# A change to a kernel

A Trainium2 kernel in Tile. Each change is traced through the code before it is run; then its result is given, and at the end why.

## The inputs

From the reference program:

~~~python
D_MODEL = 1024
BATCH = 1
SEQ = 512
DEPTH = 1
HEAD_DIM = 64
N_HEADS_A = 8
N_KV_A = 2
N_HEADS_B = 8
N_KV_B = 2
WIDTH_A = N_HEADS_A * HEAD_DIM
WIDTH_B = N_HEADS_B * HEAD_DIM
MIX_WIDTH = WIDTH_A + WIDTH_B
Q_BLOCK = 128
WINDOW = 128
GRID_W = 64
ROPE_THETA = 10000.0
EPS = 1e-6
D_FF = ((8 * D_MODEL + 3 * 256 - 1) // (3 * 256)) * 256
IN_COLS = (N_HEADS_A + 2 * N_KV_A + N_HEADS_B + 2 * N_KV_B) * HEAD_DIM
SPLITS = tuple(int(s) for s in np.cumsum([WIDTH_A, N_KV_A * HEAD_DIM, N_KV_A * HEAD_DIM,
                                           WIDTH_B, N_KV_B * HEAD_DIM])[:])
PLE_DIM = 256
D_POOL = D_MODEL // 2
POOL_WINDOWS = (2, 4, 8, 16)
N_POOL_GROUPS = len(POOL_WINDOWS)
POOL_GROUP_DIM = D_POOL // N_POOL_GROUPS
SB_HEADS = 8
SB_HEAD_DIM = 64
D_SB = SB_HEADS * SB_HEAD_DIM
D_FF_2 = ((8 * D_MODEL // 3 + 255) // 256) * 256
D_IN = D_POOL + 3 * D_SB + 2 * D_MODEL
RMS_EPS = 1e-6
_drawn_inputs = setup_inputs
def setup_inputs(seed=0):
    out = dict(first_inputs(seed))
    for name, value in second_inputs(seed + 1).items():
        if name != "x":
            out[name + "_2"] = value
    return out
def setup_inputs(seed=0):
    import zlib
    import numpy as np
    out = dict(_drawn_inputs(seed))
    spreads = {}
    factors = {'sink_b': 8.0,
     'norm_mix_2': 7.882,
     'pool_scale_2': 8.0,
     'norm_ffn_2': 19.236,
     'norm_ple_2': 64.0,
     'norm_final_2': 7.431,
     'p_2': 3.765,
     'w_ple_gate_2': 5.641,
     'w_ple_proj_2': 3.772}
    for name, (base, spread) in spreads.items():
        noise = np.random.default_rng([zlib.crc32(name.encode()), seed]).standard_normal(out[name].shape)
        drawn = base * np.exp(spread * noise) if base else spread * noise
        out[name] = __import__('jax').numpy.asarray(drawn.astype(out[name].dtype))
    for name, factor in factors.items():
        out[name] = (out[name] * factor).astype(out[name].dtype)
    return out
~~~

## The kernel

This version passes the check below. Parts that the changes do not touch are left out, as marked.

~~~python
from contextlib import ExitStack
import concourse.bass as bass
import concourse.tile as tile
from concourse import mybir
from concourse._compat import with_exitstack
from concourse.masks import make_identity
F32 = mybir.dt.float32
F32R = mybir.dt.float32r
BF16 = mybir.dt.bfloat16
I32 = mybir.dt.int32
AF = mybir.ActivationFunctionType
ALU = mybir.AluOpType
AX = mybir.AxisListType
PSUM = bass.MemoryType.PSUM
P = 128
S = 512
D = 1024
NT = S // P
NK = D // P
EPS = 1e-6
NEG = -1.0e38
U_BUFS = 21
PRIO_A = 500
PRIO_B = 100
PRIO_S = 500
PRIO_T = 300
PRIO_N = 300
NFIRST = 4
PRIO_O = 300
@with_exitstack
def transformer_pair(ctx: ExitStack, tc: tile.TileContext, A: dict, out: bass.AP, spill: dict):
    nc = tc.nc
    const = ctx.enter_context(tc.tile_pool(name="const", bufs=1))
    rawp = ctx.enter_context(tc.tile_pool(name="rawp", bufs=2))
    up = ctx.enter_context(tc.tile_pool(name="up", bufs=U_BUFS))
    sm = ctx.enter_context(tc.tile_pool(name="sm", bufs=6))
    wt1 = ctx.enter_context(tc.tile_pool(name="wt1", bufs=4))
    BANKS = dict(acc=3, f=2, av=1, tp=2)
    ps_pool = {k: ctx.enter_context(tc.tile_pool(name="ps_" + k, bufs=b, space=PSUM)) for k, b in BANKS.items()}
    block1 = ExitStack()
    xp, rowp = [block1.enter_context(tc.tile_pool(name=n, bufs=b, side="right", reuse_waits="tile"))
                for n, b in (("xp", NT), ("rowp", 2))]
    pl = {}
    phase_stack = [ExitStack()]
    def phase(**bufs):
        phase_stack[0].close()
        phase_stack[0] = ExitStack()
        pl.clear()
        pl["lo"] = nc.vector
        for k, b in bufs.items():
            pl[k] = phase_stack[0].enter_context(
                tc.tile_pool(name=nm(k), bufs=b, reuse_waits="tile"))
        pl["wts"] = [wt1] * 4 + [pl["wt"]] * bufs["wt"] if "wt" in pl else [wt1]
        cnt[2] = -1
    cnt = [0, 0, 0, 0]
    loads = []
    def nm(s):
        cnt[0] += 1
        return f"{s}_{cnt[0]}"
    def u_tile(shape, dt=F32):
        return up.tile(shape, dt, tag="u", name=nm("u"))
    def t_tile(shape, dt=F32):
        return pl["t"].tile(shape, dt, tag="t", name=nm("t"))
    def p_tile(shape, dt=F32):
        return pl["p"].tile(shape, dt, tag="p", name=nm("p"))
    def s_tile(n, tag, dt=F32, bufs=6):
        return sm.tile([P, n], dt, tag=tag, name=nm(tag), bufs=bufs)
    def ps_tile(tag):
        return ps_pool[tag].tile([P, 512], F32, tag=tag, name=nm(tag))
    def acc_tile():
        return ps_tile("acc")
    def any_tile():
        cnt[3] += 1
        return ps_tile(("acc", "f", "acc", "f", "acc", "av")[cnt[3] % 6])
    def tp_tile():
        return ps_tile("tp")
    def av_tile():
        return ps_tile("av")
    def const_in(name, shape, pool=None):
        t = (pool or const).tile(shape, F32, name=nm("c_" + name))
        nc.sync.dma_start(out=t, in_=A[name])
        return t
    def row_in(name):
        t = pl.get("row", rowp).tile([P, D], F32, tag="row", name=nm("row"))
        nc.sync.dma_start(out=t, in_=A[name].partition_broadcast(P))
        return t
    def queue_after(later, earlier):
        tc.add_manual_dep(later.ins, earlier.ins.name,
                          mybir.DependencyInfo(mybir.DependencyClass.NoSync, mybir.DependencyReason.DATA),
                          reason="order")
    def load_w(dram, n=1024, parts=1):
        raw = rawp.tile([P, 1024], F32, tag="raw", name=nm("raw"))
        pools = pl["wts"]
        cnt[2] += 1
        w = pools[cnt[2] % len(pools)].tile([P, 2, 1024], F32R, tag="wt", name=nm("wt"))
        for i in range(parts):
            c = slice(i * n // parts, (i + 1) * n // parts)
            loads.append(nc.sync.dma_start(out=raw[:, c], in_=dram[:, c] if parts > 1 else dram))
            nc.scalar.activation(w[:, 0, c], raw[:, c], AF.Copy)
            pl["lo"].tensor_tensor(w[:, 1, c], raw[:, c], w[:, 0, c].bitcast(F32), op=ALU.subtract)
        return w
    def mm3(ps, st, mv, first, last):
        nc.tensor.matmul(ps, lhsT=st[0], rhs=mv[0], start=first, stop=False)
        nc.tensor.matmul(ps, lhsT=st[0], rhs=mv[1], start=False, stop=False)
        nc.tensor.matmul(ps, lhsT=st[1], rhs=mv[0], start=False, stop=last)
    def rsqrt(ms, n, out_t=None, eps=EPS):
        a = s_tile(n, f"rs_a{n}")
        i = s_tile(n, f"rs_i{n}", I32)
        y = out_t if out_t is not None else s_tile(n, f"rs_y{n}")
        t = s_tile(n, f"rs_t{n}")
        nc.vector.tensor_scalar(a, ms, eps, 0.5, op0=ALU.add, op1=ALU.mult)
        nc.vector.tensor_scalar(i, a.bitcast(I32), 1, None, op0=ALU.logical_shift_right)
        nc.vector.tensor_scalar(
            y.bitcast(I32), i, -1.0, float(0x5F3759DF - (1 << 22) - (1 << 31)),
            op0=ALU.mult, op1=ALU.add)
        for _ in range(3):
            if n == 1:
                nc.vector.scalar_tensor_tensor(t, y, a[:, 0:1], y, op0=ALU.mult, op1=ALU.mult)
            else:
                nc.vector.tensor_tensor(t, y, y, op=ALU.mult)
                nc.vector.tensor_tensor(t, t, a, op=ALU.mult)
            nc.vector.scalar_tensor_tensor(y, t, 1.5, y, op0=ALU.subtract, op1=ALU.mult)
        return y
    def mean_square(x_ap):
        junk = (p_tile if "p" in pl else t_tile)([P, D], BF16)
        ms = s_tile(1, "ms")
        nc.scalar.activation(junk, x_ap, AF.Square, scale=1.0 / 32.0, accum_out=ms)
        return ms
    def transpose_tile(h_t, hT, tt):
        for kq in range(2):
            pt = tp_tile()
            for j in range(4):
                k = kq * 4 + j
                nc.tensor.transpose(pt[:, j * P:(j + 1) * P], h_t[:, k * P:(k + 1) * P], ident)
            split_many([(pt[:, j * P:(j + 1) * P], hT[kq * 4 + j][:, 0, tt * P:(tt + 1) * P],
                         hT[kq * 4 + j][:, 1, tt * P:(tt + 1) * P]) for j in range(4)])
    pending = []
    def flush():
        while pending:
            transpose_tile(*pending.pop(0))
    def new_hT():
        return [u_tile([P, 2, S], F32R) for _ in range(NK)]
    def tok(t, c0, c1):
        return (t[:, 0, c0:c1], t[:, 1, c0:c1])
    def wcols(w, c0, c1):
        return (w[:, 0, c0:c1], w[:, 1, c0:c1])
    def t_mm(ps, w, off, hT, c0, c1):
        n = len(hT)
        for k in range(n):
            mm3(ps[:, :c1 - c0], wcols(w, off + k * P, off + (k + 1) * P), tok(hT[k], c0, c1),
                k == 0, k == n - 1)
    def n_mm(ps, aT, ws, tt, c0=0, n=512):
        for k in range(len(aT)):
            c = (k % 2) * 512 + c0
            mm3(ps[:, :n], tok(aT[k], tt * P, (tt + 1) * P), wcols(ws[k // 2], c, c + n),
                k == 0, k == len(aT) - 1)
    def split_many(parts, scale=None):
        for src, hi, lo in parts:
            if scale is None:
                nc.scalar.activation(hi, src, AF.Copy)
            else:
                nc.scalar.activation(hi, src, AF.Copy, scale=scale)
        for src, hi, lo in parts:
            if scale is None:
                nc.vector.tensor_tensor(lo, src, hi.bitcast(F32), op=ALU.subtract)
            else:
                nc.vector.scalar_tensor_tensor(lo, src, scale, hi.bitcast(F32), op0=ALU.mult, op1=ALU.subtract)
    def split_from(src, hi, lo, scale=None, lo_eng=None):
        if scale is None:
            nc.scalar.activation(hi, src, AF.Copy)
            (lo_eng or nc.vector).tensor_tensor(lo, src, hi.bitcast(F32), op=ALU.subtract)
        else:
            nc.scalar.activation(hi, src, AF.Copy, scale=scale)
            (lo_eng or nc.vector).scalar_tensor_tensor(lo, src, scale, hi.bitcast(F32),
                                                       op0=ALU.mult, op1=ALU.subtract)
    phase(t=5, c0=1, p=10, pt=4, sq=3, c1=1)
    c1 = pl["c1"]
    g_mix = const.tile([P, NK], F32, name="g_mix")
    nc.scalar.dma_start(out=g_mix, in_=A["g_mix_pre"])
    ident = const.tile([P, P], F32, name="ident")
    nc.scalar.preload_act_table_set("exp_and_others")
    make_identity(nc, ident)
    ones = const.tile([P, 1], F32, name="ones")
    nc.vector.memset(ones, 1.0)
    xT = []
    g0 = [ps_tile(t) for t in ("acc", "acc", "acc", "f")]
    for kp in range(4):
# ... lines 188 to 199 left out
    ctab = pl["c0"].tile([P, NT, 3, 64], F32, name="ctab")
    stab = pl["c0"].tile([P, NT, 3, 64], F32, name="stab")
    gqk = pl["c0"].tile([P, 4, 64], F32, name="gqk")
    msx = const.tile([P, NT], F32, name="msx")
    x_t = []
# ... lines 205 to 211 left out
        for t, nme in ((ctab, "cosB"), (stab, "sinB")):
            nc.sync.dma_start(out=t[:, :, 2], in_=A[nme])
        for i, nme in enumerate(("q_norm_a", "k_norm_a")):
# ... lines 215 to 221 left out
    def load_x():
        for tt in range(NT):
            xt = xp.tile([P, D], F32, tag="x", name=nm("x"))
            x_t.append(xt)
            queue_after(nc.sync.dma_start(out=xt, in_=A["x"][tt * P:(tt + 1) * P, :]), loads[-1])
            nc.scalar.activation(p_tile([P, D], BF16), xt, AF.Square, scale=1.0 / 32.0, accum_out=msx[:, tt:tt + 1])
    def load_q(n):
        for _ in range(n):
            wq[2].append(load_w(A["w_in"][8 + len(wq[2])]))
# ... lines 231 to 233 left out
    rx = const.tile([P, NT], F32, name="rx")
    rsqrt(msx, NT, rx)
    rx2 = const.tile([P, NT], F32, name="rx2")
    nc.vector.tensor_tensor(rx2, rx, rx, op=ALU.mult)
    rx8 = const.tile([P, NT], F32, name="rx8")
    nc.vector.tensor_scalar(rx8, rx, 0.125, None, op0=ALU.mult)
    nrx8 = const.tile([P, NT], F32, name="nrx8")
    nc.vector.tensor_scalar(nrx8, rx, -0.125, None, op0=ALU.mult)
    def rope(dst, src, ct, st, e1, e2):
        t1 = t_tile(list(dst.shape))
        d = [slice(None)] * (len(dst.shape) - 1)
        lo, hi = tuple(d + [slice(0, 32)]), tuple(d + [slice(32, 64)])
        e1.tensor_tensor(t1, src, ct, op=ALU.mult)
        nc.vector.tensor_tensor(dst[lo], src[hi], st[lo], op=ALU.mult)
        nc.vector.tensor_tensor(dst[hi], src[lo], st[hi], op=ALU.mult)
        e2.tensor_tensor(dst, dst, t1, op=ALU.add)
    def head_scale(src, H, tt):
        sq = t_tile([P, H, 64])
        nc.scalar.activation(sq, src, AF.Square, scale=0.125)
        m = s_tile(H, f"hms{H}")
        nc.vector.tensor_reduce(m, sq, axis=AX.X, op=ALU.add)
        nc.vector.tensor_scalar(m, m, rx2[:, tt:tt + 1], None, op0=ALU.mult)
        return rsqrt(m, H)
    KT = [u_tile([P, 2, S], F32R) for _ in range(4)]
    VT = [c1.tile([P, 4, 64], F32, name=f"v1_{tt}") for tt in range(NT)]
    rk4 = c1.tile([P, NT, 4], F32, name="rk4")
    mk = const.tile([P, NT, 2], F32, name="mk")
    kn = []
    for tt in range(NT):
        ps = g0[tt]
# ... lines 264 to 278 left out
    for tt in range(NT):
# ... lines 280 to 282 left out
        pt = tp_tile()
# ... lines 284 to 287 left out
    scA = const.tile([P, 8, NT], F32, name="scA")
    QT = [[u_tile([P, 2, 2, 256], F32R) for _ in range(4)] for _ in range(2)]
    def q_group(ws, tt, ti, tag):
        ps = ps_tile(tag)
# ... lines 292 to 300 left out
        pt = tp_tile()
# ... lines 302 to 305 left out
        src = pt.rearrange("p (b a c) -> p b a c", b=2, a=2)
        parts = []
        for b in range(2):
            for s in range(2):
                r = slice(s * 64, s * 64 + 64)
                o = slice(64 - s * 64, 128 - s * 64)
                Q = QT[tt // 2][ti + b]
                parts.append((src[r, b], Q[r, :, s, c], Q[o, :, s, c]))
        split_many(parts)
    def stack_q(Q, src, c0, c1):
        parts = []
        for s in range(2):
            r = slice(s * 64, s * 64 + 64)
            o = slice(64 - s * 64, 128 - s * 64)
            parts.append((src[r], Q[r, s, c0:c1], Q[o, s, c0:c1]))
        return parts
    def q_view(half, ti, hp):
        return QT[half][ti + hp // 2][:, hp % 2]
    sink = const.tile([P, 8], F32, name="sink")
    nc.sync.dma_start(out=sink, in_=A["sink_b"].partition_broadcast(P))
    nsink = const.tile([P, 8], F32, name="nsink")
# ... lines 327 to 329 left out
    def out_pair(o, g, half, hp):
        sq = pl["sq"].tile([P, 256], F32, tag="sq", name=nm("sq"))
        nc.scalar.activation(sq, o, AF.Square)
        sqs = sq_t.setdefault((g, half), [])
        if 0 < hp < 4 - half:
            nc.vector.tensor_tensor(sqs[0], sqs[0], sq, op=ALU.add)
        else:
            sqs.append(sq)
        if hp % 2 == 0:
            OT[g, half, hp // 2] = u_tile([P, 2, 2, 256], F32R)
        t = OT[g, half, hp // 2][:, hp % 2]
        split_from(o, t[:, 0], t[:, 1], scale=g_grp[:, 4 * g + hp:4 * g + hp + 1])
    def pt_tile(shape):
        return pl["pt"].tile(shape, F32, tag="pt", name=nm("pt"))
    def a_weights(h, half):
        hp, s, kv = h // 2, h % 2, h // 4
        Q = q_view(half, 0, hp)
        mx, den = s_tile(2, "mx"), s_tile(2, "den")
        sps, pn = [], []
# ... lines 349 to 386 left out
    def b_unit(hp, half, o):
        kv = hp // 2
        Q = q_view(half, 2, hp)
        inner = 1 - half
        slots = [(0, 1 - inner), (0, inner), (1, inner), (1, 1 - inner)]
        mx = s_tile(4, "mx")
        ps_l = {}
        for i, (s, j) in enumerate(slots):
            tt = 2 * half + j
            a, b = max(tt - 1, 0), min(tt + 1, NT - 1)
            W = (b - a + 1) * P
# ... lines 398 to 408 left out
        def by_head(t):
            return t.rearrange("p (s j) -> p s j", s=2)
# ... lines 411 to 430 left out
        for n, kc in enumerate(both + (third,)):
# ... lines 432 to 436 left out
            W = len(use) * P
            PT = pt_tile([P, S])
# ... lines 439 to 443 left out
    rg = const.tile([P, 8], F32, name="rg")
    def group_rstd(g, half):
        pst = tp_tile()
        for j in range(2):
            for i, sq in enumerate(sq_t[g, half]):
                nc.tensor.matmul(pst[:, j:j + 1], lhsT=sq[:, j * P:(j + 1) * P], rhs=ones,
                                 start=i == 0, stop=i == len(sq_t[g, half]) - 1, skip_group_check=True)
        gms = s_tile(2, "gms")
        nc.vector.tensor_scalar(gms, pst[:, 0:2], 1.0 / 512.0, None, op0=ALU.mult)
        c = 4 * g + 2 * half
        rsqrt(gms, 2, rg[:, c:c + 2])
    mixed = {}
    def w_out_part(g, cg, tt, ws, tag):
        half, j = tt // 2, tt % 2
        if g == 1 and cg == 0:
            mixed[tt] = u_tile([P, D])
        m = mixed[tt][:, cg * 512:cg * 512 + 512]
        ps = ps_tile(tag)
# ... lines 462 to 471 left out
    def q_fill(ti, tt, tag="f"):
        if ti not in wq:
            wq[ti] = [load_w(A["w_in"][4 + kp]) for kp in range(4)]
        q_group(wq[ti], tt, ti, tag)
    wo = {}
    def wo_fill(g, cg, tt, tag="f"):
        if (g, cg, tt // 2) not in wo:
            wo[g, cg, tt // 2] = [load_w(A["w_out"][cg, kp]) for kp in ((0, 1), (2, 3))[g]]
        w_out_part(g, cg, tt, wo[g, cg, tt // 2], tag)
    def norm_fill(tt):
        if tt == 0:
            rows[0] = (row_in("norm_mix_post"), row_in("norm_ffn_pre"))
        post_norm_then_pre(nc, mixed[tt], x_t[tt], *rows[0], mean_square, rsqrt)
    hT = []
    def tr_fill(tt):
        if tt == 0:
            hT.extend(new_hT())
        transpose_tile(mixed[tt], hT, tt)
    rows = [None]
    load_q(4 - len(wq[2]))
    for tt in range(NT):
        q_fill(2, tt, ("acc", "f")[tt % 2])
    def wo_list(g, tts):
        return [(wo_fill, g, cg, tt) for cg in range(2) for tt in tts]
    quiet = wo_list(1, (2, 3)) + [(fn, tt) for fn in (norm_fill, tr_fill) for tt in range(2)]
    FILL = [dict(zip((0, 1, 4, 6, 8, 9, 10, 11), [(q_fill, 0, tt) for tt in range(NT)] + wo_list(1, (0, 1)))),
            dict(zip(range(12), wo_list(0, (0, 1)) + quiet))]
    def fill(half):
        if cnt[1] in FILL[half]:
            fn, *a = FILL[half][cnt[1]]
            fn(*a)
        cnt[1] += 1
    for half in range(2):
        cnt[1] = 0
# ... lines 506 to 525 left out
    for tt in (2, 3):
        for cg in range(2):
            wo_fill(0, cg, tt, "f" if tt == 2 else "acc")
    phase(wf=2, t=6, wt=3)
    pl["wts"] = [pl["wf"]] * 2 + [pl["wt"]] * 2 + [wt1] * 4
    cnt[2] = -1
    silus = []
    SPLITS = ((0, 6), (6, 14), (14, 22))
    def glu(hT, wg, wu, gt, halves):
        for c0, c1 in halves:
            n = c1 - c0
            pg, pu = any_tile(), any_tile()
            t_mm(pg, wg, 0, hT, c0, c1)
            t_mm(pu, wu, 0, hT, c0, c1)
            s = t_tile([P, S])
            silus.append(nc.scalar.activation(s[:, :n], pg[:, :n], AF.Silu))
            nc.vector.tensor_tensor(s[:, :n], s[:, :n], pu[:, :n], op=ALU.mult)
            split_from(s[:, :n], gt[:, 0, c0:c1], gt[:, 1, c0:c1], lo_eng=nc.gpsimd)
    def ffn(hT, wgate, wup, wdown, evac, between):
        for si, (f0, f1) in enumerate(SPLITS):
            gT = []
            fs = list(range(f0, f1))
            nfirst = NFIRST if si == 0 else 0
            pl["lo"] = nc.vector if si else nc.gpsimd
            for f in fs:
                gT.append(u_tile([P, 2, S], F32R))
            head = [(load_w(wgate[f]), load_w(wup[f])) for f in fs[:nfirst]]
            if si == 0:
                pl["lo"] = nc.vector
                for fn, *a in between.get(-1, ()):
                    fn(*a)
            for c0, c1 in ((0, 256), (256, 512)):
                for i in range(nfirst):
                    for fn, *a in between.get((i, c0), ()):
                        fn(*a)
                    glu(hT, head[i][0], head[i][1], gT[i], ((c0, c1),))
            for i, f in enumerate(fs[nfirst:]):
                glu(hT, load_w(wgate[f]), load_w(wup[f]), gT[nfirst + i], ((0, 512),))
            nkp = (f1 - f0) // 2
            ws = [[load_w(wdown[cg, f0 // 2 + kp]) for kp in range(nkp)] for cg in range(2)]
            for tt in range(NT):
                pss = []
                for cg in range(2):
                    ps = any_tile()
                    n_mm(ps, gT, ws[cg], tt)
                    pss.append(ps)
                evac(si, tt, pss)
    acc1 = [None] * NT
    hT2 = [None]
    def evac1(si, tt, pss):
        if si == 0:
            acc1[tt] = u_tile([P, D])
        for cg in range(2):
            c = slice(cg * 512, cg * 512 + 512)
            if si == 0:
                nc.vector.tensor_copy(acc1[tt][:, c], pss[cg])
            else:
                nc.vector.tensor_tensor(acc1[tt][:, c], pss[cg], acc1[tt][:, c], op=ALU.add)
        if si == 2:
            if tt == 0:
                hT2[0] = new_hT()
                rows[0] = (row_in("norm_ffn_post"), row_in("norm_mix_2"))
            m, xt = acc1[tt], x_t[tt]
            post_norm_then_pre(nc, m, xt, rows[0][0], rows[0][1], mean_square, rsqrt)
            nc.sync.dma_start(out=spill["x2"][tt], in_=xt)
            flush()
            pending.append((m, hT2[0], tt))
    def late_norm(tt):
        with tc.high_priority(offset=PRIO_N):
            norm_fill(tt)
    ffn(hT, A["w_gate"], A["w_up"], A["w_down"], evac1,
        {-1: [(late_norm, 2), (late_norm, 3)], (1, 0): [(tr_fill, 2)], (0, 256): [(tr_fill, 3)]})
    hT = hT2[0]
    phase_stack[0].close()
    block1.close()
    phase(v=4, t=4, ta=2, kl=2, nx=4, o=2, p=7, pt=3, c2=1)
    tables = nc.scalar.preload_act_table_set("natural_log_exp_and_others")
    for i in silus:
        queue_after(tables, i)
    restart = pl["c2"].tile([P, S], F32, name="restart")
    nc.gpsimd.memset(restart, 1.0)
    nc.gpsimd.memset(restart[:, 256:257], 0.0)
    KLs = [pl["kl"].tile([P, 2, S], F32R, tag="kl", name=nm("kl")) for _ in range(2)]
    for t in KLs:
        nc.gpsimd.memset(t.rearrange("p a b -> p (a b)").bitcast(F32), 0.0)
    V2 = [pl["v"].tile([P, 8, P], F32R, tag="v", name=nm("v")) for _ in range(NT)]
    ws = [load_w(A["w_v"][kp]) for kp in range(4)]
    for tt in range(NT):
        ps = ps_tile("f")
# ... lines 615 to 618 left out
    def u_part(f):
        w = load_w(A["w_u"][f])
        ps = ps_tile("f")
        t_mm(ps, w, 0, hT, 0, S)
        uT = pl["nx"].tile([P, 16 + S], F32, tag="nx", name=nm("nx"))
        nc.gpsimd.memset(uT[:, 0:16], 0.0)
        nc.scalar.activation(uT[:, 16:], ps, AF.Copy)
        return uT
    def pool_group(g, uT):
        w = 2 << g
        cur = uT
        for lv in range(g + 1):
            sh = 1 << lv
            nx = pl["nx"].tile([P, 16 + S], F32, tag="nx", name=nm("nx"))
# ... lines 633 to 641 left out
        pT = u_tile([P, 2, S], F32R)
        split_from(po, pT[:, 0], pT[:, 1])
        return pT
    def o_tile(n=S):
        return pl["o"].tile([P, n], F32, tag="o", name=nm("o"))
    def av_evac(av, o, s, c0=0, n=S):
        t = pl["ta"].tile([P, S], F32, tag="ta", name=nm("ta"))
        r = slice(s * 64, s * 64 + 64)
        nc.scalar.activation(t[0:64, :n], av[64:128, :n], AF.Copy)
        nc.vector.tensor_tensor(o[r, c0:c0 + n], av[0:64, :n], t[0:64, :n], op=ALU.add)
    def half_transposes(pn, kcs):
        PT = []
        for b in range(len(kcs) // 2):
# ... lines 655 to 660 left out
            t = pl["pt"].tile([P, 2, 2, 256], F32R, tag="pt", name=nm("pt"))
# ... lines 662 to 664 left out
        return PT
    def half_av(av, v, PT, kc, first, last):
        t = PT[kc // 2]
        nc.tensor.matmul(av[:, :256], lhsT=v, rhs=t[:, 0, kc % 2], start=first, stop=False)
        nc.tensor.matmul(av[:, :256], lhsT=v, rhs=t[:, 1, kc % 2], start=False, stop=last)
    yb, exps = [], []
    def sb_qk(hp):
        Q = u_tile([P, 2, S], F32R)
        KH = u_tile([P, 2, S], F32R)
        KL = KLs[hp % 2]
        wq = load_w(A["w_q"][hp])
        wk = load_w(A["w_k"][hp])
        ps = ps_tile("f")
        t_mm(ps, wq, 0, hT, 0, 512)
        split_many(stack_q(Q, ps, 0, S), scale=0.125)
        ps = ps_tile("f")
# ... lines 681 to 693 left out
        def keep_causal(t, fill):
            v = t[:, :n] if nq == 1 else t[:, :n].rearrange("p (a b) -> p a b", a=nq)
            if nq == 1:
                v, pt = t[:, q_base:q_base + P], [[-1, P]]
                nc.gpsimd.affine_select(out=v, in_=v, pattern=pt, compare_op=ALU.is_gt, fill=fill,
                                        base=0, channel_multiplier=1)
            else:
                nc.gpsimd.affine_select(out=v, in_=v, pattern=pat, compare_op=ALU.is_gt, fill=fill,
                                        base=q_base, channel_multiplier=1)
# ... lines 703 to 715 left out
        def logits(z, tt, c0, W):
            q0, q1 = tt * P, (tt + 1) * P
            nc.tensor.matmul(z[:, c0:c0 + W], lhsT=Q[:, s, q0:q1], rhs=KH[:, s, :W], start=True, stop=False,
                             skip_group_check=True)
            nc.tensor.matmul(z[:, c0:c0 + W], lhsT=Q[:, s, q0:q1], rhs=KL[:, s, :W], start=False, stop=True,
                             skip_group_check=True)
# ... lines 722 to 736 left out
    def sb_out(hp, s, half, o, pn, kcs):
        PT = half_transposes(pn, kcs)
        av = av_tile()
        for kc in kcs:
            half_av(av, V2[kc][:, 2 * hp + s], PT, kc, kc == 0, kc == kcs[-1])
        av_evac(av, o, s, 256 * half, 256)
    def gate(name, f):
        wg = load_w(A["w_" + name][f])
        pg = ps_tile("f")
        t_mm(pg, wg, 0, hT, 0, 512)
        t = t_tile([P, S])
        (nc.vector.tensor_copy if f % 2 else nc.scalar.copy)(t, pg)
        nc.sync.dma_start(out=spill[name][f], in_=t)
# ... lines 750 to 753 left out
    def u_fill(g):
        pooled[g] = pool_group(g, u_part(g))
    def pool_fill(g):
        ps = ps_tile("f")
        t_mm(ps, wpl, g * P, [pooled[g]], 0, 512)
        ya[g] = u_tile([P, 2, S], F32R)
        split_from(ps, ya[g][:, 0], ya[g][:, 1], scale=pool_sc[:, g:g + 1])
    def gate_fill(_):
        gate(*gates.pop(0))
    U, Y, G = u_fill, pool_fill, gate_fill
# ... lines 764 to 786 left out
    for f2 in range(4):
        wb = load_w(A["w_branch_a"][f2])
        pa.append(u_tile([P, 2, S]))
        for fi in range(2):
            ps = ps_tile("f")
            t_mm(ps, wb, fi * 512, ya, 0, 512)
            nc.scalar.copy(pa[f2][:, fi], ps)
    phase(wt=5, t=8, row=2, pT=2)
    mT = [u_tile([P, 2, S], F32R) for _ in range(NK)]
    for f2 in range(4):
        wb = load_w(A["w_branch_b"][f2])
# ... lines 798 to 812 left out
    g_ffn = row_in("norm_ffn_2")
    ws = [[load_w(A["w_out_2"][cg, kp]) for kp in range(4)] for cg in range(2)]
    hT = new_hT()
    x_t = []
    for tt in range(NT):
        xt = u_tile([P, D])
        nc.sync.dma_start(out=xt, in_=spill["x2"][tt])
        for cg in range(2):
# ... lines 821 to 825 left out
        hn = u_tile([P, D])
        scale_rows(nc, hn, xt, r, g_ffn)
        flush()
        pending.append((hn, hT, tt))
        x_t.append(xt)
    pT = []
    for k in range(2):
        raw = t_tile([P, S])
        nc.sync.dma_start(out=raw, in_=A["pT"][k])
        t = pl["pT"].tile([P, 2, S], F32R, tag="pT", name=nm("pT"))
        split_from(raw, t[:, 0], t[:, 1])
        pT.append(t)
    hT3 = [None]
    def evac2(si, tt, pss):
        xt = x_t[tt]
        for cg in range(2):
            c = slice(cg * 512, cg * 512 + 512)
            nc.vector.tensor_tensor(xt[:, c], pss[cg], xt[:, c], op=ALU.add)
        if si == 2:
            if tt == 0:
                hT3[0] = new_hT()
                rows[0] = row_in("norm_ple_2")
            r = rsqrt(mean_square(xt), 1)
            hn = u_tile([P, D])
            scale_rows(nc, hn, xt, r, rows[0])
            flush()
            pending.append((hn, hT3[0], tt))
    ffn(hT, A["w_ffn_gate"], A["w_ffn_up"], A["w_ffn_down"], evac2, {(2, 0): [(flush,)]})
    hT = hT3[0]
    wp = [load_w(A["w_ple_proj"][cg]) for cg in range(2)]
    pp = []
    for tt in range(NT):
        t = u_tile([P, D])
        for cg in range(2):
# ... lines 860 to 866 left out
    ws = [[load_w(A["w_ple_gate"][cg, kp]) for kp in range(4)] for cg in range(2)]
    for tt in range(NT):
        xt = x_t[tt]
# ... lines 870 to 872 left out
        for n, (c0, c1) in enumerate(parts):
# ... lines 874 to 892 left out
    phase_stack[0].close()
def scale_rows(nc, out, x, r, g):
    for c in (slice(0, 512), slice(512, 1024)):
        nc.vector.scalar_tensor_tensor(out[:, c], x[:, c], r, g[:, c], op0=ALU.mult, op1=ALU.mult)
def post_norm_then_pre(nc, m, xt, g_post, g_pre, mean_square, rsqrt):
    r = rsqrt(mean_square(m), 1)
    nc.vector.scalar_tensor_tensor(m, m, r, g_post, op0=ALU.mult, op1=ALU.mult)
    nc.vector.tensor_tensor(xt, xt, m, op=ALU.add)
    r2 = rsqrt(mean_square(xt), 1)
    scale_rows(nc, m, xt, r2, g_pre)
def _arrays(inputs):
    import numpy as np
    def c(a):
        return np.ascontiguousarray(a)
    def natural(w):
        K, N = w.shape
        return c(w.reshape(K // 256, 2, 128, N // 512, 512).transpose(3, 0, 2, 1, 4)
                 .reshape(N // 512, K // 256, 128, 1024))
    def stationary(w):
        K, N = w.shape
        return c(w.reshape(K // 128, 128, N // 128, 128).transpose(2, 1, 0, 3).reshape(N // 128, 128, K))
    def pair(a):
        n = a.shape[0]
        return c(a.reshape(n // 2, 2, 128, 512).transpose(0, 2, 1, 3).reshape(n // 2, 128, 1024))
# ... lines 917 to 921 left out
    w2 = i["w_in_2"][0]
# ... lines 923 to 927 left out
    ang_b = t.astype(f4)[:, None] * fb
    def table(fn, ang, sign):
        v = fn(ang.astype(np.float64)).astype(f4)
        v = np.concatenate([sign * v, v], axis=1).astype(f4)
        return c(v.reshape(4, 128, 64).transpose(1, 0, 2))
# ... lines 933 to 938 left out
    return {
# ... lines 940 to 950 left out
        "w_gate": stationary(i["w_gate"][0]),
        "w_up": stationary(i["w_up"][0]),
        "w_down": natural(i["w_down"][0]),
        "norm_ffn_post": c(i["norm_ffn_post"][0]),
# ... lines 955 to 970 left out
        "w_ffn_down": natural(i["w_ffn_down_2"][0]),
# ... lines 972 to 982 left out
def _build(arrays):
    import concourse.bacc as bacc
    nc = bacc.Bacc("TRN2", target_bir_lowering=False, num_devices=1)
    aps = {}
    for name, a in arrays.items():
        aps[name] = nc.dram_tensor("in_" + name, a.shape, mybir.dt.from_np(a.dtype), kind="ExternalInput").ap()
    out = nc.dram_tensor("out_y", (S, D), F32, kind="ExternalOutput").ap()
    spill = {
        "x2": nc.dram_tensor("spill_x2", (NT, P, D), F32, kind="Internal").ap(),
        "ga": nc.dram_tensor("spill_ga", (NK, P, S), F32, kind="Internal").ap(),
        "gb": nc.dram_tensor("spill_gb", (NK, P, S), F32, kind="Internal").ap(),
    }
    with tile.TileContext(nc) as tc:
        transformer_pair(tc, aps, out, spill)
    return nc
def kernel(**inputs):
    from concourse.bass_utils import run_bass_kernel_spmd
    arrays = _arrays(inputs)
    nc = _build(arrays)
    r = run_bass_kernel_spmd(nc, [{"in_" + k: v for k, v in arrays.items()}], core_ids=[0])
    return r.results[0]["out_y"].reshape(1, S, D)
~~~

## The check

Each version is built for the chip and then run in the instruction-level simulator with its race detector on. The run must end, and the outputs must be finite and agree with the reference within bounds. A version can fail by a data race, a semaphore race, a deadlock, NaN or inf, wrong values, a read of memory that it has not written, or a refusal by the build. The simulator fills memory that was never written with NaN and refuses most reads of bytes that still belong to an earlier tile. Tile gives a tile its slot at its first write; tiles of one tag take their slots in the order in which the code first writes them, while other ready work may be reordered; a deadlock over slots is found when the kernel is built. The race detector takes semaphore waits and drains, with what follows from them, as order. Queue order serves between TensorE's matmuls and transposes, except in the row-tile case below; on another engine it does not order a compute instruction's write after an earlier compute instruction's read, whatever the distance. It also counts as data races, when nothing orders them, two engines on one PSUM bank and 32-partition quadrant, reads included; two matmuls from different row tiles of one tiling mode into one bank and quadrant; and two Pool instructions in which different Q7 cores both read or both write the same 16 partitions, the cores being counted from each operand's start partition. A wait on an engine's compute instruction covers its earlier compute instructions. Most reads of SBUF or PSUM bytes last written under another tensor's name are refused, padding included.

## Change 1, to the kernel above

~~~diff
--- before.py
+++ after.py
@@ -25,7 +25,7 @@
 PRIO_S = 500
 PRIO_T = 300
 PRIO_N = 300
-NFIRST = 4
+NFIRST = 6
 PRIO_O = 300
 @with_exitstack
 def transformer_pair(ctx: ExitStack, tc: tile.TileContext, A: dict, out: bass.AP, spill: dict):
@@ -52,7 +52,7 @@
                 tc.tile_pool(name=nm(k), bufs=b, reuse_waits="tile"))
         pl["wts"] = [wt1] * 4 + [pl["wt"]] * bufs["wt"] if "wt" in pl else [wt1]
         cnt[2] = -1
-    cnt = [0, 0, 0, 0]
+    cnt = [0, 0, 0, 0, 0]
     loads = []
     def nm(s):
         cnt[0] += 1
@@ -173,6 +173,243 @@
             nc.scalar.activation(hi, src, AF.Copy, scale=scale)
             (lo_eng or nc.vector).scalar_tensor_tensor(lo, src, scale, hi.bitcast(F32),
                                                        op0=ALU.mult, op1=ALU.subtract)
+    silus = []
+    GROUPS = (4, 4, 4, 4)
+    NF = 22
+    def any8():
+        cnt[3] += 1
+        return ps_tile(("acc", "f", "acc", "tp", "acc", "f", "av", "tp")[cnt[3] % 8])
+    def load_raw(dram):
+        pools = pl["raws"]
+        cnt[4] += 1
+        raw = pools[cnt[4] % len(pools)].tile([P, 1024], F32, tag="raw", name=nm("raw"))
+        loads.append(nc.sync.dma_start(out=raw, in_=dram))
+        return raw
+    def w8(src):
+        pools = pl["wts"]
+        cnt[2] += 1
+        w = pools[cnt[2] % len(pools)].tile([P, 2, 1024], F32R, tag="wt", name=nm("wt"))
+        split_from(src, w[:, 0], w[:, 1])
+        return w
+    def w4(src):
+        w = u_tile([P, 2, 512], F32R)
+        split_from(src, w[:, 0], w[:, 1])
+        return w
+    def flat(t):
+        return t.rearrange("p a b -> p (a b)")
+    def sums(b11, b12, b21, b22):
+        e = pl["e"]
+        ta, tb = (e.tile([P, 2, 512], F32, tag="e", name=nm("e")) for _ in range(2))
+        add = nc.gpsimd.tensor_tensor
+        add(ta[:, 0], b11, b12, op=ALU.add)
+        add(tb[:, 0], ta[:, 0], b22, op=ALU.add)
+        add(tb[:, 1], b12, b22, op=ALU.add)
+        wb = w8(flat(tb))
+        add(ta[:, 1], tb[:, 0], b21, op=ALU.add)
+        wa = w8(flat(ta))
+        return wb, wa
+    def left_tiles():
+        X = {}
+        for n in ("a11", "a12"):
+            X[n] = [u_tile([P, 2, 2, 256], F32R) for _ in range(2)]
+        return X
+    def left_late(X):
+        for n in ("a22", "p1", "s2", "s3", "p4"):
+            X[n] = [pl["sh"].tile([P, 2, 2, 256], F32R, tag="sh", name=nm("sh")) for _ in range(2)]
+    def left_block(X, n, src, j):
+        pt = tp_tile()
+        for k in range(4):
+            nc.tensor.transpose(pt[:, k * P:(k + 1) * P], src[:, k * P:(k + 1) * P], ident)
+        v = pt.rearrange("p (a k c) -> p a k c", a=2, k=2)
+        c = slice(j * P, (j + 1) * P)
+        split_many([(v[:, a], X[n][a][:, :, 0, c], X[n][a][:, :, 1, c]) for a in range(2)])
+    def left_raw(X, h, j):
+        left_block(X, "a11", h[:, 0:512], j)
+        left_block(X, "a12", h[:, 512:1024], j)
+    def left_rest(X, h0, h1, j):
+        c1, c2 = u_tile([P, 2, 512]), u_tile([P, 2, 512])
+        sub = nc.vector.tensor_tensor
+        sub(c1[:, 0], h1[:, 0:512], h1[:, 512:1024], op=ALU.subtract)
+        sub(c1[:, 1], h0[:, 0:512], c1[:, 0], op=ALU.subtract)
+        left_block(X, "s2", c1[:, 1], j)
+        sub(c2[:, 0], h0[:, 0:512], h1[:, 0:512], op=ALU.subtract)
+        left_block(X, "s3", c2[:, 0], j)
+        left_block(X, "p1", c1[:, 0], j)
+        left_block(X, "a22", h1[:, 512:1024], j)
+        sub(c2[:, 1], h0[:, 512:1024], c1[:, 1], op=ALU.subtract)
+        left_block(X, "p4", c2[:, 1], j)
+    def prod(ps, w, off, X, first):
+        for k in range(4):
+            x = X[k // 2][:, k % 2]
+            st = wcols(w, off + k * P, off + (k + 1) * P)
+            mv = (x[:, 0], x[:, 1])
+            for n, (a, b) in enumerate(((0, 0), (0, 1), (1, 0))):
+                nc.tensor.matmul(ps[:, :256], lhsT=st[a], rhs=mv[b], start=first and k == 0 and n == 0,
+                                 stop=k == 3 and n == 2, skip_group_check=True)
+    def silu(out, src):
+        silus.append(nc.scalar.activation(out, src, AF.Silu))
+    def glu_head(X, E, wg, f):
+        G = load_raw(wg[f])
+        w = w8(G)
+        ps = any8()
+        prod(ps, w, 0, X["a11"], True)
+        nc.scalar.activation(E[:, 0], ps[:, :256], AF.Copy)
+        prod(ps, w, 512, X["a12"], False)
+        silu(E[:, 2], ps[:, :256])
+    def glu(X, E, wg, wu, f, dst):
+        h = slice(0, 256)
+        tt = nc.vector.tensor_tensor
+        G, Uw = load_raw(wg[f]), load_raw(wu[f])
+        head = E is not None
+        if not head:
+            E = pl["ee"].tile([P, 4, 256], F32, tag="ee", name=nm("ee"))
+            wG = w8(G)
+        wb, wa = sums(G[:, 0:512], Uw[:, 0:512], G[:, 512:1024], Uw[:, 512:1024])
+        w22 = w4(Uw[:, 512:1024])
+        if not head:
+            pp = any8()
+            prod(pp, wG, 0, X["a11"], True)
+            nc.scalar.activation(E[:, 0], pp[:, h], AF.Copy)
+        up = t_tile([P, 2, 256])
+        pn = any8()
+        prod(pn, wb, 0, X["s2"], True)
+        tt(E[:, 1], pn[:, h], E[:, 0], op=ALU.subtract)
+        pq = any8()
+        prod(pq, wb, 512, X["s3"], True)
+        tt(up[:, 1], E[:, 1], pq[:, h], op=ALU.subtract)
+        pr = any8()
+        prod(pr, wa, 0, X["p1"], True)
+        tt(up[:, 1], pr[:, h], up[:, 1], op=ALU.add)
+        prod(pq, wa, 512, X["a22"], False)
+        tt(E[:, 3], pq[:, h], E[:, 1], op=ALU.subtract)
+        silu(E[:, 3], E[:, 3])
+        if not head:
+            prod(pp, wG, 512, X["a12"], False)
+            silu(E[:, 2], pp[:, h])
+        prod(pr, w22, 0, X["p4"], False)
+        tt(up[:, 0], pr[:, h], E[:, 1], op=ALU.add)
+        tt(dst, E[:, 2:4].rearrange("p a b -> p (a b)"), flat(up), op=ALU.mult)
+    def down_left(ra, last):
+        rb = u_tile([P, 4, 256])
+        sub = nc.gpsimd.tensor_tensor
+        sub(rb[:, 0], ra[:, 1], ra[:, 3], op=ALU.subtract)
+        sub(rb[:, 1], ra[:, 0], rb[:, 0], op=ALU.subtract)
+        sub(rb[:, 2], ra[:, 0], ra[:, 1], op=ALU.subtract)
+        sub(rb[:, 3], ra[:, 2], rb[:, 1], op=ALU.subtract)
+        T = [u_tile([P, 2, 2, 256], F32R) for _ in range(3)]
+        t0 = last if last is not None else u_tile([P, 2, 2, 256], F32R)
+        i0 = 0 if last is None else 1
+        split_from(ra[:, 0], t0[:, 0, i0], t0[:, 1, i0])
+        for t, src in ((T[0], flat(ra[:, 2:4])), (T[1], flat(rb[:, 0:2])), (T[2], flat(rb[:, 2:4]))):
+            split_from(src, t[:, 0].rearrange("p a b -> p (a b)"), t[:, 1].rearrange("p a b -> p (a b)"))
+        names = dict(a11=(t0, i0), a12=(T[0], 0), a22=(T[0], 1), p1=(T[1], 0), s2=(T[1], 1), s3=(T[2], 0), p4=(T[2], 1))
+        return t0, names
+    def down_weights(wdown, f1, f2):
+        K1, K2 = load_raw(wdown[f1]), load_raw(wdown[f2])
+        w11 = w4(K1[:, 0:512])
+        wb, wa = sums(K1[:, 0:512], K1[:, 512:1024], K2[:, 0:512], K2[:, 512:1024])
+        return dict(b11=(w11, 0), t2=(wb, 0), t3=(wb, 512), t1=(wa, 0), t4=(wa, 512)), K2
+    def down7(wdown, fs, left, acc, fresh):
+        n = len(left)
+        W, K2 = zip(*[down_weights(wdown, fs[i], fs[n + i]) for i in range(n)])
+        tt = nc.vector.tensor_tensor
+        pt = nc.gpsimd.tensor_tensor
+        lo, hi = slice(0, 512), slice(512, 1024)
+        def product(banks, x, b, first):
+            for j in range(2):
+                for i in range(n):
+                    t, a = left[i][x]
+                    w, off = W[i][b]
+                    st = (t[:, 0, a, j * P:(j + 1) * P], t[:, 1, a, j * P:(j + 1) * P])
+                    mv = wcols(w, off, off + 512)
+                    for m, (u, v) in enumerate(((0, 0), (0, 1), (1, 0))):
+                        nc.tensor.matmul(banks[j], lhsT=st[u], rhs=mv[v], start=first and i == 0 and m == 0,
+                                         stop=i == n - 1 and m == 2, skip_group_check=True)
+        bp = [any8() for _ in range(2)]
+        product(bp, "a11", "b11", True)
+        v = [t_tile([P, 512]) for _ in range(2)]
+        for j in range(2):
+            nc.scalar.activation(v[j], bp[j], AF.Copy)
+        bn = [any8() for _ in range(2)]
+        product(bn, "s2", "t2", True)
+        for j in range(2):
+            tt(v[j], bn[j], v[j], op=ALU.subtract)
+        bq = [any8() for _ in range(2)]
+        product(bq, "s3", "t3", True)
+        wv = [t_tile([P, 512]) for _ in range(2)]
+        for j in range(2):
+            tt(wv[j], v[j], bq[j], op=ALU.subtract)
+            if not fresh:
+                pt(acc[2 + j][:, hi], acc[2 + j][:, hi], wv[j], op=ALU.add)
+                pt(acc[2 + j][:, lo], acc[2 + j][:, lo], v[j], op=ALU.subtract)
+                pt(acc[j][:, hi], acc[j][:, hi], v[j], op=ALU.add)
+        br = [any8() for _ in range(2)]
+        product(br, "p1", "t1", True)
+        for j in range(2):
+            tt(acc[2 + j][:, hi], br[j], wv[j] if fresh else acc[2 + j][:, hi], op=ALU.add)
+        product(bq, "a22", "t4", False)
+        for j in range(2):
+            if fresh:
+                tt(acc[2 + j][:, lo], bq[j], v[j], op=ALU.subtract)
+            else:
+                tt(acc[2 + j][:, lo], bq[j], acc[2 + j][:, lo], op=ALU.add)
+        for i in range(n):
+            w2 = w8(K2[i])
+            W[i].update(b21=(w2, 0), b22=(w2, 512))
+        product(bp, "a12", "b21", False)
+        for j in range(2):
+            if fresh:
+                nc.scalar.activation(acc[j][:, lo], bp[j], AF.Copy)
+            else:
+                tt(acc[j][:, lo], bp[j], acc[j][:, lo], op=ALU.add)
+        product(br, "p4", "b22", False)
+        for j in range(2):
+            tt(acc[j][:, hi], br[j], v[j] if fresh else acc[j][:, hi], op=ALU.add)
+    def ffn(X, wgate, wup, wdown, acc, fresh, late, evac):
+        heads = {}
+        pl["lo"] = nc.vector
+        for f in range(NFIRST):
+            heads[f] = u_tile([P, 4, 256])
+            glu_head(X, heads[f], wgate, f)
+            for fn, *a in late.get(f, ()):
+                fn(*a)
+        held = []
+        def release():
+            nonlocal fresh
+            while held:
+                down7(wdown, *held.pop(), acc, fresh)
+                fresh = False
+        f0 = 0
+        for n in GROUPS:
+            fs, left, last = list(range(f0, f0 + n)), [], None
+            for i in range(n // 2):
+                ra = u_tile([P, 4, 256])
+                for half, f in ((0, fs[i]), (1, fs[n // 2 + i])):
+                    glu(X, heads.get(f), wgate, wup, f, flat(ra[:, 2 * half:2 * half + 2]))
+                    if i == 0 and half == 0:
+                        release()
+                last, names = down_left(ra, last if i % 2 else None)
+                left.append(names)
+            held.append((fs, left))
+            f0 += n
+        gT = []
+        for f in range(f0, NF):
+            g = t_tile([P, S])
+            glu(X, None, wgate, wup, f, g)
+            if f == f0:
+                release()
+            gT.append(u_tile([P, 2, S], F32R))
+            split_from(g, gT[-1][:, 0], gT[-1][:, 1])
+        ws = [w8(load_raw(wdown[f])) for f in range(f0, NF)]
+        for tt in range(NT):
+            pss = []
+            for cg in range(2):
+                ps = any_tile()
+                for i, t in enumerate(gT):
+                    mm3(ps, tok(t, tt * P, (tt + 1) * P), wcols(ws[i], cg * 512, cg * 512 + 512),
+                        i == 0, i == len(gT) - 1)
+                pss.append(ps)
+            evac(tt, pss)
     phase(t=5, c0=1, p=10, pt=4, sq=3, c1=1)
     c1 = pl["c1"]
     g_mix = const.tile([P, NK], F32, name="g_mix")
@@ -482,11 +719,11 @@
         if tt == 0:
             rows[0] = (row_in("norm_mix_post"), row_in("norm_ffn_pre"))
         post_norm_then_pre(nc, mixed[tt], x_t[tt], *rows[0], mean_square, rsqrt)
-    hT = []
+    hX = {}
     def tr_fill(tt):
         if tt == 0:
-            hT.extend(new_hT())
-        transpose_tile(mixed[tt], hT, tt)
+            hX.update(left_tiles())
+        left_raw(hX, mixed[tt], tt)
     rows = [None]
     load_q(4 - len(wq[2]))
     for tt in range(NT):
@@ -526,78 +763,38 @@
     for tt in (2, 3):
         for cg in range(2):
             wo_fill(0, cg, tt, "f" if tt == 2 else "acc")
-    phase(wf=2, t=6, wt=3)
-    pl["wts"] = [pl["wf"]] * 2 + [pl["wt"]] * 2 + [wt1] * 4
-    cnt[2] = -1
-    silus = []
-    SPLITS = ((0, 6), (6, 14), (14, 22))
-    def glu(hT, wg, wu, gt, halves):
-        for c0, c1 in halves:
-            n = c1 - c0
-            pg, pu = any_tile(), any_tile()
-            t_mm(pg, wg, 0, hT, c0, c1)
-            t_mm(pu, wu, 0, hT, c0, c1)
-            s = t_tile([P, S])
-            silus.append(nc.scalar.activation(s[:, :n], pg[:, :n], AF.Silu))
-            nc.vector.tensor_tensor(s[:, :n], s[:, :n], pu[:, :n], op=ALU.mult)
-            split_from(s[:, :n], gt[:, 0, c0:c1], gt[:, 1, c0:c1], lo_eng=nc.gpsimd)
-    def ffn(hT, wgate, wup, wdown, evac, between):
-        for si, (f0, f1) in enumerate(SPLITS):
-            gT = []
-            fs = list(range(f0, f1))
-            nfirst = NFIRST if si == 0 else 0
-            pl["lo"] = nc.vector if si else nc.gpsimd
-            for f in fs:
-                gT.append(u_tile([P, 2, S], F32R))
-            head = [(load_w(wgate[f]), load_w(wup[f])) for f in fs[:nfirst]]
-            if si == 0:
-                pl["lo"] = nc.vector
-                for fn, *a in between.get(-1, ()):
-                    fn(*a)
-            for c0, c1 in ((0, 256), (256, 512)):
-                for i in range(nfirst):
-                    for fn, *a in between.get((i, c0), ()):
-                        fn(*a)
-                    glu(hT, head[i][0], head[i][1], gT[i], ((c0, c1),))
-            for i, f in enumerate(fs[nfirst:]):
-                glu(hT, load_w(wgate[f]), load_w(wup[f]), gT[nfirst + i], ((0, 512),))
-            nkp = (f1 - f0) // 2
-            ws = [[load_w(wdown[cg, f0 // 2 + kp]) for kp in range(nkp)] for cg in range(2)]
-            for tt in range(NT):
-                pss = []
-                for cg in range(2):
-                    ps = any_tile()
-                    n_mm(ps, gT, ws[cg], tt)
-                    pss.append(ps)
-                evac(si, tt, pss)
-    acc1 = [None] * NT
+    def ffn_phase():
+        phase(sh=10, raw2=1, wt=1, t=5, ee=1, e=3)
+        pl["wts"] = [wt1] * 4 + [pl["wt"]]
+        pl["raws"] = [rawp] * 2 + [pl["raw2"]]
+    for tt in (2, 3):
+        with tc.high_priority(offset=PRIO_N):
+            norm_fill(tt)
+    for tt in range(NT):
+        nc.sync.dma_start(out=spill["x1"][tt], in_=x_t[tt])
+    block1.close()
+    ffn_phase()
+    left_late(hX)
+    acc1 = [u_tile([P, D]) for _ in range(NT)]
     hT2 = [None]
-    def evac1(si, tt, pss):
-        if si == 0:
-            acc1[tt] = u_tile([P, D])
+    def evac1(tt, pss):
         for cg in range(2):
             c = slice(cg * 512, cg * 512 + 512)
-            if si == 0:
-                nc.vector.tensor_copy(acc1[tt][:, c], pss[cg])
-            else:
-                nc.vector.tensor_tensor(acc1[tt][:, c], pss[cg], acc1[tt][:, c], op=ALU.add)
-        if si == 2:
-            if tt == 0:
-                hT2[0] = new_hT()
-                rows[0] = (row_in("norm_ffn_post"), row_in("norm_mix_2"))
-            m, xt = acc1[tt], x_t[tt]
-            post_norm_then_pre(nc, m, xt, rows[0][0], rows[0][1], mean_square, rsqrt)
-            nc.sync.dma_start(out=spill["x2"][tt], in_=xt)
-            flush()
-            pending.append((m, hT2[0], tt))
-    def late_norm(tt):
-        with tc.high_priority(offset=PRIO_N):
-            norm_fill(tt)
-    ffn(hT, A["w_gate"], A["w_up"], A["w_down"], evac1,
-        {-1: [(late_norm, 2), (late_norm, 3)], (1, 0): [(tr_fill, 2)], (0, 256): [(tr_fill, 3)]})
+            nc.vector.tensor_tensor(acc1[tt][:, c], pss[cg], acc1[tt][:, c], op=ALU.add)
+        if tt == 0:
+            hT2[0] = new_hT()
+            rows[0] = [pl["e"].tile([P, D], F32, tag="e", name=nm("row")) for _ in range(2)]
+            for t, nme in zip(rows[0], ("norm_ffn_post", "norm_mix_2")):
+                nc.sync.dma_start(out=t, in_=A[nme].partition_broadcast(P))
+        m, xt = acc1[tt], load_raw(spill["x1"][tt])
+        post_norm_then_pre(nc, m, xt, rows[0][0], rows[0][1], mean_square, rsqrt)
+        nc.sync.dma_start(out=spill["x2"][tt], in_=xt)
+        flush()
+        pending.append((m, hT2[0], tt))
+    def rest1(j):
+        left_rest(hX, mixed[j], mixed[2 + j], j)
+    ffn(hX, A["w_gate"], A["w_up"], A["w_down"], acc1, True, {2: [(rest1, 0)], 4: [(rest1, 1)]}, evac1)
     hT = hT2[0]
-    phase_stack[0].close()
-    block1.close()
     phase(v=4, t=4, ta=2, kl=2, nx=4, o=2, p=7, pt=3, c2=1)
     tables = nc.scalar.preload_act_table_set("natural_log_exp_and_others")
     for i in silus:
@@ -791,7 +988,7 @@
             ps = ps_tile("f")
             t_mm(ps, wb, fi * 512, ya, 0, 512)
             nc.scalar.copy(pa[f2][:, fi], ps)
-    phase(wt=5, t=8, row=2, pT=2)
+    phase(wt=5, t=8, row=2)
     mT = [u_tile([P, 2, S], F32R) for _ in range(NK)]
     for f2 in range(4):
         wb = load_w(A["w_branch_b"][f2])
@@ -812,8 +1009,10 @@
             split_from(gb, mT[f][:, 0], mT[f][:, 1])
     g_ffn = row_in("norm_ffn_2")
     ws = [[load_w(A["w_out_2"][cg, kp]) for kp in range(4)] for cg in range(2)]
-    hT = new_hT()
-    x_t = []
+    hX = left_tiles()
+    x_t, h_t = [], []
+    def raw2(tt):
+        left_raw(hX, h_t[tt], tt)
     for tt in range(NT):
         xt = u_tile([P, D])
         nc.sync.dma_start(out=xt, in_=spill["x2"][tt])
@@ -825,9 +1024,33 @@
         r = rsqrt(mean_square(xt), 1)
         hn = u_tile([P, D])
         scale_rows(nc, hn, xt, r, g_ffn)
+        if tt in (1, 2):
+            raw2(tt - 1)
+        h_t.append(hn)
+        x_t.append(xt)
+    ffn_phase()
+    left_late(hX)
+    hT3 = [None]
+    def evac2(tt, pss):
+        xt = x_t[tt]
+        for cg in range(2):
+            c = slice(cg * 512, cg * 512 + 512)
+            nc.vector.tensor_tensor(xt[:, c], pss[cg], xt[:, c], op=ALU.add)
+        if tt == 0:
+            hT3[0] = new_hT()
+            rows[0] = pl["e"].tile([P, D], F32, tag="e", name=nm("row"))
+            nc.sync.dma_start(out=rows[0], in_=A["norm_ple_2"].partition_broadcast(P))
+        r = rsqrt(mean_square(xt), 1)
+        hn = u_tile([P, D])
+        scale_rows(nc, hn, xt, r, rows[0])
         flush()
-        pending.append((hn, hT, tt))
-        x_t.append(xt)
+        pending.append((hn, hT3[0], tt))
+    def rest2(j):
+        left_rest(hX, h_t[j], h_t[2 + j], j)
+    ffn(hX, A["w_ffn_gate"], A["w_ffn_up"], A["w_ffn_down"], x_t, False,
+        {1: [(rest2, 0)], 3: [(rest2, 1)]}, evac2)
+    hT = hT3[0]
+    phase(wt=5, t=8, row=2, pT=2)
     pT = []
     for k in range(2):
         raw = t_tile([P, S])
@@ -835,23 +1058,6 @@
         t = pl["pT"].tile([P, 2, S], F32R, tag="pT", name=nm("pT"))
         split_from(raw, t[:, 0], t[:, 1])
         pT.append(t)
-    hT3 = [None]
-    def evac2(si, tt, pss):
-        xt = x_t[tt]
-        for cg in range(2):
-            c = slice(cg * 512, cg * 512 + 512)
-            nc.vector.tensor_tensor(xt[:, c], pss[cg], xt[:, c], op=ALU.add)
-        if si == 2:
-            if tt == 0:
-                hT3[0] = new_hT()
-                rows[0] = row_in("norm_ple_2")
-            r = rsqrt(mean_square(xt), 1)
-            hn = u_tile([P, D])
-            scale_rows(nc, hn, xt, r, rows[0])
-            flush()
-            pending.append((hn, hT3[0], tt))
-    ffn(hT, A["w_ffn_gate"], A["w_ffn_up"], A["w_ffn_down"], evac2, {(2, 0): [(flush,)]})
-    hT = hT3[0]
     wp = [load_w(A["w_ple_proj"][cg]) for cg in range(2)]
     pp = []
     for tt in range(NT):
@@ -950,7 +1156,7 @@
         "norm_ffn_pre": c(i["norm_ffn_pre"][0]),
         "w_gate": stationary(i["w_gate"][0]),
         "w_up": stationary(i["w_up"][0]),
-        "w_down": natural(i["w_down"][0]),
+        "w_down": c(i["w_down"][0].reshape(22, 128, 1024)),
         "norm_ffn_post": c(i["norm_ffn_post"][0]),
         "pT": c(i["p_2"][0, 0].T.reshape(2, 128, 512)),
         "norm_mix_2": c(i["norm_mix_2"][0]),
@@ -968,7 +1174,7 @@
         "norm_ffn_2": c(i["norm_ffn_2"][0]),
         "w_ffn_gate": stationary(i["w_ffn_gate_2"][0]),
         "w_ffn_up": stationary(i["w_ffn_up_2"][0]),
-        "w_ffn_down": natural(i["w_ffn_down_2"][0]),
+        "w_ffn_down": c(i["w_ffn_down_2"][0].reshape(22, 128, 1024)),
         "norm_ple_2": c(i["norm_ple_2"][0]),
         "w_ple_gate": natural(i["w_ple_gate_2"][0]),
         "w_ple_proj": natural(i["w_ple_proj_2"][0])[:, 0],
@@ -988,6 +1194,7 @@
         aps[name] = nc.dram_tensor("in_" + name, a.shape, mybir.dt.from_np(a.dtype), kind="ExternalInput").ap()
     out = nc.dram_tensor("out_y", (S, D), F32, kind="ExternalOutput").ap()
     spill = {
+        "x1": nc.dram_tensor("spill_x1", (NT, P, D), F32, kind="Internal").ap(),
         "x2": nc.dram_tensor("spill_x2", (NT, P, D), F32, kind="Internal").ap(),
         "ga": nc.dram_tensor("spill_ga", (NK, P, S), F32, kind="Internal").ap(),
         "gb": nc.dram_tensor("spill_gb", (NK, P, S), F32, kind="Internal").ap(),
~~~

### Trace

1. Diff inventory, in order.
- `NFIRST` 4→6, and `cnt` gains a fifth entry for raw-pool rotation.
- New helpers: `any8` rotates all eight PSUM banks. `load_raw` uses tag "raw"; `w8` uses tag "wt", 8 KiB; `w4` uses tag "u". `sums` uses tag "e". The `left_*` functions use "u" and "sh". `prod`, `glu_head`, `glu`, `down_*`, `down7` and `ffn` follow.
- `tr_fill` now fills `hX`; the old `glu` and `ffn` go.
- `ffn_phase`: `phase(sh=10, raw2=1, wt=1, t=5, ee=1, e=3)`, five "wt" entries, three "raw" entries.
- `x_t` is spilled to `spill["x1"]`, `block1` closes earlier, and `evac1` reloads from x1.
- Second block: the same `ffn`, with `x_t` as accumulator; pT loading moves later.
- Host: `w_down` and `w_ffn_down` become `[22,128,1024]`; DRAM "x1" is added.

2. Is the seven-product algebra right in `glu`? Take b11=G first half, b12=U first half, b21=G second, b22=U second. Then tb0=b11+b12+b22, tb1=b12+b22, ta0=b11+b12, ta1=the sum of all four. On the left, p1=a21−a22, s2=a11−p1, s3=a11−a21, p4=a12−s2.
E1=s2·tb0−a11·b11. E1−s3·tb1+p1·ta0 reduces to a21·b12+a22·b22, the up half for late tokens. (s3·tb1+a22·ta1)−E1 gives a21·b11+a22·b21. p1·ta0+p4·b22+E1 gives a11·b12+a12·b22. All four blocks are right.

3. `left_block` layout: "p (a k c)" puts K-tile 2a+k in `X[n][a][:, k]`, and `prod` reads `X[k // 2][:, k % 2]`. The two agree. Columns are `j*P`, with tokens 0–255 from tiles 0,1 and 256–511 from tiles 2,3. `rest1(j)` pairs `mixed[j]` with `mixed[2 + j]`, which matches.

4. `down_left` and `down7`: ra[0]=a11, ra[1]=a21, ra[2]=a12, ra[3]=a22, with feature pairs `fs[i]` and `fs[2+i]` on both the glu and the weight side. T[0]=(a12,a22), T[1]=(p1,s2) and T[2]=(s3,p4) match `names`. The fresh and non-fresh evacuations each add the same four blocks. Correct.

5. PSUM accumulation with `first=False`: does `prod(pq, wa, 512, X["a22"], False)` add to the earlier product? The earlier `prod` on that bank began with start=True on the same 256 columns, which then stay marked. The Trainium skill's PSUM page says a matmul without `first_mm` adds where the bit is set and that last_mm has no effect. No other group opens in that tile. It adds as intended.

6. Banks: `down7` holds bp, bn, bq, br, eight consecutive `any8` tags: acc×3, f×2, tp×2, av×1. These equal `BANKS` exactly. Earlier holders all end in earlier code, so each gets a bank. In `glu` four consecutive tags never ask for more than two acc.

7. "u" slots, 21. The busiest point is the first `down7`, after f=4: a11 and a12 4, left tiles 7, head 5 one, ra 1, w11 2, acc 4: total 19. At evacuation: acc 4, gT 6, new hT 8: 18. Both fit.

8. "raw", 3 slots: `down7` loads K1,K2,K1,K2. The fourth shares its pool class with the first, whose readers (`sums`, `w4`) come earlier in the code. "t", 5 slots: in the tail g is live with v×2 and wv×2, exactly 5. "e", 3 slots: two per `sums`. "ee", 1: one per glu. None of these waits on later code.

9. "wt" in `glu` and `down7`: slots are `[wt1] * 4 + [pl["wt"]]`, with wt1 bufs=4 and wt=1, so 5. `glu` uses wG, wb, wa: 3. In `down7`: wb,wa,wb,wa, then two `w8(K2[i])`, so the sixth needs a slot back. The first wb serves "t2" and "t3", both multiplied before the `w8(K2[i])` lines. The sixth therefore proceeds.

10. "wt" in the tail: `ws = [w8(load_raw(wdown[f])) for f in range(f0, NF)]`. GROUPS sums to 16, so f0=16, and NF=22 makes six tiles. Who frees a slot for the sixth? The consumer is `for tt in range(NT)`, with for each cg a chain over i=0..5. Every ws[i] is read at tt=0,1,2,3 and both cg. ws[0] ends at tt=3, cg=1, i=0.
By pool class, six consecutive draws from a five-cycle give five wt1 draws against 4 slots, or two wt draws against 1. Either way ws[5] waits for an earlier member of ws to be released.

11. Could reordering finish an earlier weight's uses without ws[5]? That would need all eight (tt, cg) groups to run their i<5 matmuls before any ends. `any_tile` has the cycle acc,f,acc,f,acc,av: six tags on six banks. The seventh group repeats a tag whose banks are all held. Those are freed only after `evac`, which needs the i=5 matmul, which needs ws[5]. Hence ws[5] waits on ws[0..4], they wait on tt=3, tt=3 waits on a bank, and the bank waits on ws[5]. The cycle closes on every schedule.

12. Could another slot appear? `phase` is not called between the tail and the evacuation, and `w8` passes no bufs. `pl["wts"]` is set only in `ffn_phase`. No further slot exists.

13. Space: u 84, wt1 32, rawp 8, and the phase sh 40 + raw2 4 + wt 8 + t 10 + ee 4 + e 12 = 78 KiB; in all 202 KiB, 206848 bytes. Printed const tiles come to about 1.1 KB, and the sm tags at 6×32 bytes to roughly 4 KB, near 212000 against about 208 KiB. Some const and sm tiles lie in left-out lines, so the sum cannot be closed; it seems to fit narrowly.

14. Remaining places. x1 is written from `x_t` after both norms and read in `evac1` under the same tensor name. Gpsimd operands are all SBUF, and Vector instructions take one PSUM input each. `w_down` reshaped to `[22,128,1024]` gives 128 feature rows by all D columns, as `down7` and the tail read it.

15. Weighing: arithmetic, banks and the other tags hold. The six tail weights on five slots are a certain cycle in the first `ffn`, found when the build allocates slots. A space refusal is only possible. The forecast is a deadlock.

Verdict before the run: it deadlocks (chance of passing: 4 in 100).

### Result

The version deadlocked.

~~~text
DeadlockException: Deadlock detected!
Tile wt_1212_6434 (needed by I-6435, InstActivation from kernel.py::170) is waiting for a slot of tag 'wt' of pool 'wt1' (bufs=4); all of that tag's slots are held by wt_1202_6409, wt_1204_6414, wt_1206_6419, wt_1208_6424.
Tile raw_1257_6673 (needed by I-6674, InstDMACopy from kernel.py::186) is waiting for a slot of tag 'raw' of pool 'rawp' (bufs=2); all of that tag's slots are held by raw_1211_6432, raw_1225_6489.
Tile f_1272_6738 (needed by I-6739, InstMatmult from kernel.py::103) is waiting for a slot of tag 'f' of pool 'ps_f' (bufs=2); all of that tag's slots are held by f_1213_6437, f_1238_6528.
Tile acc_1273_6757 (needed by I-6758, InstMatmult from kernel.py::103) is waiting for a slot of tag 'acc' of pool 'ps_acc' (bufs=3); all of that tag's slots are held by acc_1214_6456, acc_1239_6547, acc_1256_6652.
If the tiles on a line above must be live at the same time, raise bufs= for their tag or give some of them another tag.
  line 1208, in kernel: nc = _build(arrays)
  line 1202, in _build: with tile.TileContext(nc) as tc:
~~~

## Trying a fix

Step 10 found this: wt_1212_6434 is the sixth of `ws`, and wt_1202, wt_1204, wt_1206 and wt_1208 hold `wt1`. The raw, f and acc lines follow from it. The sixth weight needs existing 8 KiB; two 4 KiB "sh" slots are free after the last `glu`.

~~~diff
--- before.py
+++ after.py
@@ -401,5 +401,9 @@
             gT.append(u_tile([P, 2, S], F32R))
             split_from(g, gT[-1][:, 0], gT[-1][:, 1])
-        ws = [w8(load_raw(wdown[f])) for f in range(f0, NF)]
+        ws = [w8(load_raw(wdown[f])) for f in range(f0, NF - 1)]
+        raw_last = load_raw(wdown[NF - 1])
+        w_last = [pl["sh"].tile([P, 2, 512], F32R, tag="sh", name=nm("sh")) for _ in range(2)]
+        for cg, t in enumerate(w_last):
+            split_from(raw_last[:, cg * 512:cg * 512 + 512], t[:, 0], t[:, 1])
         for tt in range(NT):
             pss = []
@@ -407,6 +411,6 @@
                 ps = any_tile()
                 for i, t in enumerate(gT):
-                    mm3(ps, tok(t, tt * P, (tt + 1) * P), wcols(ws[i], cg * 512, cg * 512 + 512),
-                        i == 0, i == len(gT) - 1)
+                    mv = wcols(ws[i], cg * 512, cg * 512 + 512) if i < len(ws) else wcols(w_last[cg], 0, 512)
+                    mm3(ps, tok(t, tt * P, (tt + 1) * P), mv, i == 0, i == len(gT) - 1)
                 pss.append(ps)
             evac(tt, pss)
~~~

Five "wt" draws now meet five slots. The two new "sh" tiles wait only for left operands whose last products precede them in the code, so the cycle opens, in both calls of `ffn`, with no added space. In the second tail "u" holds at most x_t 4, gT 6, hT3 8 and hn 2: 20 of 21. The close space total and left-out lines remain as risks, along with a fault at run time that the build stopped short of. Chance of passing: 77 in 100.

The patched version passed the check.

The run bears out the cause and the patch as a whole; the patched version was not run on a chip. The patch cures the fault: the sixth weight gets real storage, and all the products stay. The split into "sh" must wait for left operands that the last `glu` call reads. Raising `wt=1` to `wt=2` with a second `pl["wt"]` entry would also give a sixth slot, but its 8 KiB would bring the pools that step 13 adds up from 202 to 210 KiB, above the 208 KiB it counts with.

## Why change 1 failed

Tiles that are live together must fit the slots of their tag; the message gives the rule in its closing advice. A list that every output chain reads is live as a whole until the last chain has read it, unless the banks let all chains start before any ends.

Before the change, `SPLITS` also made lists of down weights, of six, eight and eight tiles. In the first block `pl["wts"]` had eight entries, two from `wf`, two from `wt` and four from `wt1`, each within its pool's `bufs`. In the second the rotation had nine. The change kept a list of six and cut the rotation to five.

On a chip. The build stops while the instructions are being ordered, so no program exists and nothing reaches a chip.

The trace in hindsight. The forecast was right, and by the true cause: steps 10 and 11 decided it.

Step 12 is false in "`pl["wts"]` is set only in `ffn_phase`": `phase` assigns it too, here with the same five entries, so the count stands. Step 11 asks too much in "to run their i<5 matmuls": freeing `ws[0]` takes only the i=0 matmuls of all eight groups, and the six banks rule that out too.

The message settles step 10's two cases in favour of `wt1`, and its f and acc lines are the seventh and eighth chains of step 11. Step 8 left the `load_raw(spill["x1"][tt])` loads of `evac1` uncounted; one of them waits in the message, but only as a consequence.

Step 7 is false in calling the first `down7` the busiest point for "u": it leaves out the two `hn` tiles of `evac2`, with which the forecast of the fix reaches 20. That still fits 21, and the message lists no wait on "u".

Step 13 rested partly on left-out const and sm tiles. The patched version keeps every pool at its size and passed, so its doubt over space is closed.

To carry over. When a rewrite holds a list of weights across a loop over all output tiles, count the list against the slots of its tag. Then check whether the PSUM banks let every output chain start before any of them ends.
